# A change to a kernel

A Trainium2 kernel in raw Bass. Each change is traced through the code before it is run; then its result is given, and at the end why.

## The inputs

From the reference program:

~~~python
D_MODEL = 2048
BATCH = 1
SEQ = 1024
DEPTH = 1
DEC_BATCH = 1
DEC_SEQ = 32
PAST_LEN = 512
CHUNK = 64
HEAD_DIM = 64
MIX_WIDTH = D_MODEL
N_HEADS_TOTAL = MIX_WIDTH // HEAD_DIM
H_A = 3 * N_HEADS_TOTAL // 8
H_B = 3 * N_HEADS_TOTAL // 8
H_B_KV = H_B // 3
H_C = N_HEADS_TOTAL - H_A - H_B
W_A = H_A * HEAD_DIM
W_B = H_B * HEAD_DIM
KV_B = H_B_KV * HEAD_DIM
W_C = H_C * HEAD_DIM
SB_BLOCK = 128
WINDOW = 128
B_PREV_CHUNKS = WINDOW // CHUNK
C_PREV_CHUNKS = 8
C_REACH = C_PREV_CHUNKS * CHUNK
REL_CLIP = 128
NORM_EPS = 1e-6
MASK_VALUE = -1e30
SPLIT_SIZES = (W_A, W_A, W_A, W_A, W_B, KV_B, KV_B, W_B, W_C, W_C, W_C, W_C)
D_IN = sum(SPLIT_SIZES)
kernel_name = 'hybrid_streaming_sb_swa_chunkband_step'
_drawn_inputs = setup_inputs
def setup_inputs(seed: int = 0) -> dict:
    key = jax.random.key(seed)
    ks = jax.random.split(key, 14)
    lb, lc = min(WINDOW, PAST_LEN), min(C_REACH, PAST_LEN)
    f32 = jnp.float32
    return {
        'x_prompt': jax.random.normal(ks[0], (BATCH, SEQ, D_MODEL), f32),
        'x_sample': jax.random.normal(ks[1], (DEC_BATCH, DEC_SEQ, D_MODEL), f32),
        'cache_a_k': jax.random.normal(ks[2], (DEPTH, DEC_BATCH, PAST_LEN, H_A, HEAD_DIM), f32),
        'cache_a_v': jax.random.normal(ks[3], (DEPTH, DEC_BATCH, PAST_LEN, H_A, HEAD_DIM), f32),
        'cache_b_k': jax.random.normal(ks[4], (DEPTH, DEC_BATCH, lb, H_B_KV, HEAD_DIM), f32),
        'cache_b_v': jax.random.normal(ks[5], (DEPTH, DEC_BATCH, lb, H_B_KV, HEAD_DIM), f32),
        'cache_c_k': jax.random.normal(ks[6], (DEPTH, DEC_BATCH, lc, H_C, HEAD_DIM), f32),
        'cache_c_v': jax.random.normal(ks[7], (DEPTH, DEC_BATCH, lc, H_C, HEAD_DIM), f32),
        'norm_pre': 1.0 + 0.1 * jax.random.normal(ks[8], (DEPTH, D_MODEL), f32),
        'norm_post': 1.0 + 0.1 * jax.random.normal(ks[9], (DEPTH, D_MODEL), f32),
        'w_in': jax.random.normal(ks[10], (DEPTH, D_MODEL, D_IN), f32) * D_MODEL ** -0.5,
        'w_out': jax.random.normal(ks[11], (DEPTH, MIX_WIDTH, D_MODEL), f32) * MIX_WIDTH ** -0.5,
        'attn_sinks': 0.5 * jax.random.normal(ks[12], (DEPTH, H_B), f32),
        'rel_bias': 0.1 * jax.random.normal(ks[13], (DEPTH, H_C, 2 * REL_CLIP + 1), f32),
    }
def setup_inputs(seed=0):
    import zlib
    import numpy as np
    out = dict(_drawn_inputs(seed))
    spreads = {}
    factors = {'attn_sinks': 6.947, 'rel_bias': 7.318}
    for name, (base, spread) in spreads.items():
        noise = np.random.default_rng([zlib.crc32(name.encode()), seed]).standard_normal(out[name].shape)
        drawn = base * np.exp(spread * noise) if base else spread * noise
        out[name] = jnp.asarray(drawn.astype(out[name].dtype))
    for name, factor in factors.items():
        out[name] = (out[name] * factor).astype(out[name].dtype)
    return out
~~~

## The kernel

This version passes the check below. Parts that the changes do not touch are left out, as marked.

~~~python
from contextlib import ExitStack
import concourse.bass as bass
import numpy as np
from concourse import mybir
F32, F32R, BF16 = mybir.dt.float32, mybir.dt.float32r, mybir.dt.bfloat16
ALU, ACT, AX = mybir.AluOpType, mybir.ActivationFunctionType, mybir.AxisListType
P = 128
D = 2048
KT = D // P
SEQ, DEC, PAST = 1024, 32, 512
TOK = SEQ + DEC
GROUPS = 3
GN = TOK // GROUPS
DH = 64
# ... lines 15 to 22 left out
NEG = -1e30
E_CAP = 2.0 ** 60
A_Q, A_K, A_V, A_G = 0, W_A, 2 * W_A, 3 * W_A
B_Q = 4 * W_A
B_K, B_V, B_G = B_Q + W_B, B_Q + W_B + KV_B, B_Q + W_B + 2 * KV_B
C_Q = B_G + W_B
C_K, C_V, C_G = C_Q + W_C, C_Q + 2 * W_C, C_Q + 3 * W_C
# ... lines 30 to 36 stand in the diff
NEW_KV = [u == 0 or KV[u] != KV[u - 1] for u in range(NU)]
SIDE = [(REP * i + r) % 2 for _, i, r in UNITS]
def tile_table():
    tiles, first = [("k", 0), ("v", 0), ("q", 0)], []
    for u, (kind, i, r) in enumerate(UNITS):
        first.append(len(tiles))
        tiles.append(("g", u))
        if u + 1 < NU:
            if NEW_KV[u + 1]:
                tiles += [("k", u + 1), ("v", u + 1)]
            tiles.append(("q", u + 1))
    return tiles, first
TILE, FIRST = tile_table()
TILES = len(TILE)
TILE_OF = {t: n for n, t in enumerate(TILE)}
HALVED = [what in "qg" and UNITS[u][0] == "b" for what, u in TILE]
# ... lines 53 to 59 stand in the diff
STEPS = {"a": len(A_STEPS), "c": TT + 1, "b": TT + 1}
STEP0 = [sum(STEPS[UNITS[v][0]] for v in range(u)) for u in range(NU + 1)]
HEADS = 2 * (TT + 1)
PV_OF = {"a": len(A_STEPS), "c": TT + 1, "b": TT + 1}
PV0 = [sum(PV_OF[UNITS[v][0]] for v in range(u)) for u in range(NU + 1)]
BAND0 = [STEP0[u] - STEP0[NA] for u in range(NU + 1)]
HEAD0 = [HEADS * (u - NA) for u in range(NU + 1)]
B0 = NA + NC
A_GROUP_END, BAND_GROUP_END = (7, 11, 12), (3, 7, 8)
def step_starts(u):
    kind, i, r = UNITS[u]
    n = STEPS[kind]
    begin, end = {"a": (0, 48), "c": (5 if i == 0 else 2, 47)}.get(kind, (0, SLOT_LEN[u]))
    if (kind, i, r) == ("b", 0, 0):
# ... lines 74 to 95 stand in the diff
    return group_end_at(u, 2)
ALL_STARTS = [s for u in range(NU) for s in START[u]]
def before_next_step(at):
    earlier, later = [s for s in ALL_STARTS if s < at + 1.2], [s for s in ALL_STARTS if s >= at + 1.2]
    if earlier:
        at = max(at, earlier[-1] + 4.0)
    return later[0] - 1.2 if later and later[0] < at + 6 else at
TURNS = {}
for u in range(NU):
    if NEW_KV[u]:
        at = {n: 12 * TILE_OF[n, u] + 0.6 for n in "kv"}
        TURNS["keys", u] = before_next_step(at["k"])
        TURNS["values", u] = before_next_step(at["v"])
        TURNS["rows", u] = before_next_step(TURNS["values", u] + 1.5)
        TURNS["cache", u] = before_next_step(SLOT[u] + 9)
USES = sorted([(START[u][i], (u, i)) for u in range(NU) for i in range(STEPS[UNITS[u][0]])] + [(at, k) for k, at in TURNS.items()])
SINGLE_STARTS = [s for u in range(NU) if UNITS[u][0] != "c" for s in START[u]]
# ... lines 113 to 119 left out
def pe_plan():
    plan = [(float(t), "product", t // 12 + 1, t % 12) for t in range(TICKS)]
    for u in range(NU):
        kind = UNITS[u][0]
        for i in range(STEPS[kind]):
            plan += [(START[u][i], "scores", u, i), (turn_at(u, i), "turn", u, i)]
        plan += [(values_at(u, n), "values", u, n) for n in range(PV_OF[kind])]
    plan += [(at, "turn_" + what, u, 0) for (what, u), at in TURNS.items()]
    return sorted(plan, key=lambda e: e[0])
def piece_at(T, q):
    return 12 * (T - 2) + 3 * q + 3.0
def act_plan():
    plan = [(piece_at(T, q) + 3.4, "hi", T, q) for T in range(1, TILES) for q in range(4)]
    for u in range(NU):
        kind = UNITS[u][0]
        for i in range(STEPS[kind]):
            s, w = START[u][i], turn_at(u, i)
            if kind == "a":
                plan += [(s + 0.7, "exp", u, i), (s + 1.7, "ln", u, i), (w - 0.9, "weights", u, i)]
# ... lines 139 to 145 stand in the diff
    return sorted(plan, key=lambda e: e[0])
def gate_at(u):
    return SLOT[u] + 14.0
def bias_at(u):
    kind, i, r = UNITS[u]
    if kind == "c":
        return unit_end_at(u - 1) + 0.3 if i == 0 else START[u - 1][-1] + 1.6
    if i == 0 and r < 2:
        return unit_end_at(NA + NC - 1) + 0.3 + 0.1 * r
    return START[u - 2][-1] + 1.2
def dve_plan():
    plan = [(piece_at(T, q) + 4.2, "lo", T, q) for T in range(1, TILES) for q in range(4)]
    plan += [(12 * (T - 1) + 9.9 + g, "out", T, g) for T in range(TILES) for g in range(GROUPS)]
    for u in range(NU):
        kind = UNITS[u][0]
        for i in range(STEPS[kind]):
            s = START[u][i]
            if kind == "a":
                plan += [(s + 1.2, "cap", u, i), (s + 2.3, "stick", u, i)]
            else:
# ... lines 166 to 176 stand in the diff
    for u in range(NU):
        if NEW_KV[u]:
            plan += [(TURNS["keys", u] + 1.6, "store_keys", u, 0), (TURNS["values", u] + 1.6, "store_values", u, 0),
                     (TURNS["rows", u] + 1.4, "store_rows", u, 0),
                     (SLOT[u] + 3.0, "cache_keys", u, 0), (SLOT[u] + 4.0, "cache_values", u, 0)]
        if UNITS[u][0] != "a":
            plan.append((bias_at(u), "bias", u, 0))
        plan.append((unit_end_at(u) + 1.6, "store_mixed", u, 0))
    return sorted(plan, key=lambda e: e[0])
# ... lines 186 to 194 left out
def build(nc, x_prompt, x_sample, cache_a_k, cache_a_v, cache_b_k, cache_b_v, cache_c_k, cache_c_v,
# ... lines 196 to 198 left out
    with ctx:
        ORIGIN, FLOATS = 16512, 53060
        ctx.enter_context(nc.sbuf_tensor("whole", [P, FLOATS], F32))
        at = [0]
        def place(name, shape, dt, floats, offset=None):
            if offset is None:
                offset = at[0]
                at[0] += floats
                assert at[0] <= FLOATS, at[0]
            return nc.alloc_sbuf_tensor_at(name, shape, dt, offset=ORIGIN + 4 * offset)
        def sem(name):
            return ctx.enter_context(nc.semaphore(name))
        ACT_N = KT * TOK
        act_hi_t = place("act_hi", [P, ACT_N + P - DEC], F32R, ACT_N + P - DEC)
        act_lo_t = place("act_lo", [P, ACT_N + P - DEC], F32R, ACT_N + P - DEC)
        act_hi = act_hi_t[:, 0:ACT_N].rearrange("p (k t) -> p k t", k=KT)
        act_lo = act_lo_t[:, 0:ACT_N].rearrange("p (k t) -> p k t", k=KT)
        res_hi = place("res_hi", [P, KT, TOK], F32, 0, 0)
        res_lo = place("res_lo", [P, KT, TOK], F32, 0, ACT_N + P - DEC)
        ring0 = at[0]
        w_raw = place("w_raw", [P, RING, PIECE], F32, RING * PIECE)
        w_lo = place("w_lo", [P, RING, PIECE], F32R, 0, ring0)
        w_hi = place("w_hi", [P, RING, PIECE], F32R, RING * PIECE)
        mask_c = place("mask_c", [P, 512], F32, 512)
# ... lines 223 to 229 stand in the diff
        arena = place("arena", [P, 13892], F32, 13892)
        kT = [arena[:, TOK * i:TOK * i + TOK] for i in (0, 1)]
        qT, gT, tmp = (arena[:, TOK * i:TOK * i + TOK] for i in (2, 3, 4))
        v_nat = [arena[:, 5280 + 1152 * i:6432 + 1152 * i].rearrange("p (b c) -> p b c", b=9) for i in (0, 1)]
        k_nat = arena[:, 7584:8736].rearrange("p (b c) -> p b c", b=9)
        kc = arena[:, 7584:8096].rearrange("p (b c) -> p b c", b=4)
        kcT = arena[:, 8736:9248]
        vc = arena[:, 9248:9760].rearrange("p (b c) -> p b c", b=4)
# ... lines 238 to 246 left out
        oT = work[:, 3076:3076 + TOK]
# ... lines 248 to 262 left out
        ps = ctx.enter_context(nc.psum_tensor("ps", [P, 8 * 512], F32))
        def bank(b, n=512, r=P, c=0):
            return ps[0:r, 512 * b + c:512 * b + c + n]
# ... lines 266 to 273 left out
        O_BANK = 7
        mixed_d = nc.dram_tensor("mixed_scratch", (D, TOK), F32, kind="Internal").ap()
        ext_d = nc.dram_tensor("rel_ext", (H_C, 384), F32, kind="Internal")
        toep_d = nc.dram_tensor("rel_toeplitz", (H_C, P, 2 * P), F32, kind="Internal").ap()
        x_in = [sem(f"x_in{i}") for i in range(3)]
        gain_in = sem("gain_in")
        x_sq, x_var, x_std, x_rstd, x_norm = (sem(n) for n in ("x_sq", "x_var", "x_std", "x_rstd", "x_norm"))
        xt_done, x_hi, x_lo = sem("xt_done"), sem("x_hi"), sem("x_lo")
        consts, zeroed = sem("consts"), sem("zeroed")
        rel_in, ext_made, ext_out, toep_out = sem("rel_in"), sem("ext_made"), sem("ext_out"), sem("toep_out")
        raw_in = [sem(f"raw_in{i}") for i in range(RING)]
        hi_made, lo_made, piece_used = sem("hi_made"), sem("lo_made"), sem("piece_used")
        proj_done, proj_out = sem("proj_done"), sem("proj_out")
        kc_in, vc_in = sem("kc_in"), sem("vc_in")
        k_stored, v_stored, cache_moved = sem("k_stored"), sem("v_stored"), sem("cache_moved")
        z_ready = sem("z_ready")
        set_free = [sem("set_free0"), sem("set_free1")]
        e_ready, e_capped, l_ready, sp_ready, sum_ready, t_ready, w_ready, carry_ready = (
# ... lines 292 to 298 stand in the diff
        mixed_in = [sem(f"mixed_in{i}") for i in range(len(MIXED_LOADS))]
        mx_hi, mx_lo = sem("mx_hi"), sem("mx_lo")
        post_in = [sem("post_in0"), sem("post_in1")]
        y_done, y_sq, y_out = sem("y_done"), sem("y_sq"), sem("y_out")
        yv_sum, yv_var, yv_std, yv_rstd = (sem(n) for n in ("yv_sum", "yv_var", "yv_std", "yv_rstd"))
        res_in = [sem("res_in0"), sem("res_in1")]
        late_res_in = [sem(f"late_res_in{i}") for i in range(5)]
        fin_made, y_stored, late_stored = sem("fin_made"), sem("y_stored"), sem("late_stored")
# ... lines 307 to 309 left out
        PARTS_OUT = {"a": ((PAST, SEQ), (0, PAST), (SEQ, TOK)), "c": ((0, PAST), (PAST, SEQ), (SEQ, TOK))}
# ... lines 311 to 325 left out
        def rows_of(t):
            return P if t < TT else DEC
        def blocks_of(u, m):
            kind = UNITS[u][0]
            if m < TT:
                n = m + 1 if kind == "a" else min(m + 1, 2 if kind == "b" else 5)
                return [(None, m + 1 - n + c, P) for c in range(n)]
            return [(c, None, P) for c in range(1 if kind == "b" else 4)] + [(None, TT, DEC)]
# ... lines 334 to 346 left out
        def units_of(kv):
            return [u for u in range(NU) if KV[u] == kv]
        def half_of(j, half):
# ... lines 350 to 352 left out
            if tt < TT:
# ... lines 354 to 357 left out
        def _(sp):
# ... lines 359 to 378 left out
            def store_prompt(u, which):
# ... lines 380 to 382 left out
                sp.dma_start(outputs_of(u, which)[0][0, 0].rearrange("(b p) h d -> p b (h d)", p=P)[:, :, P * i:P * i + P],
                             src[:, (SEQ - keep) // P:8, :]).then_inc(s, 16)
# ... lines 385 to 410 left out
            def store_mixed(u):
                kind, i, r = UNITS[u]
                sp.wait_ge(mix_made, mix_no(u, 2))
# ... lines 414 to 416 left out
                for s, row in enumerate(rows):
                    sp.dma_start(mixed_d[row:row + n, :], gT[n * s:n * s + n, :]).then_inc(mix_stored, 16)
# ... lines 419 to 434 left out
            sp.wait_ge(x_lo, 4 * (TT + 1))
            sp.wait_ge(toep_out, 16)
            for _, what, u, n in sp_plan():
                if what == "piece":
                    in_piece(u, n)
                elif what == "store_keys":
                    wait_turned(sp, ("keys", u))
# ... lines 442 to 449 left out
                elif what == "cache_keys":
                    sp.wait_ge(k_stored, 32 * (KV[u] + 1))
# ... lines 452 to 503 left out
            sp.wait_ge(mix_stored, STORED[NU - 3])
# ... lines 505 to 508 left out
            sp.wait_ge(mix_stored, STORED[NU - 2])
            mixed_load(3)
            store_mixed(NU - 1)
            sp.wait_ge(mix_stored, STORED[NU - 1])
# ... lines 513 to 525 left out
            for j, tt in enumerate(TOKSETS[1]):
                for half in (0, 1):
                    c = slice(1024 * half, 1024 * half + 1024)
                    sp.wait_ge(fin_made, 2 * tt + half + 1)
                    if tt < TT:
# ... lines 531 to 534 left out
        def _(pe):
            mm = nc.tensor.matmul
            def x_tile(t):
                rows = rows_of(t)
                for g in range(4):
# ... lines 540 to 542 left out
                    for c in range(4):
                        last = nc.tensor.transpose(bank(X + g, rows, P, rows * c),
# ... lines 545 to 547 left out
            def product(g, q):
                for kk in range(4):
# ... lines 550 to 552 left out
                    mm(bank(g, GN), wh, ah, start=(k == 0), stop=False)
                    mm(bank(g, GN), wh, al, start=False, stop=False)
                    last = mm(bank(g, GN), wl, ah, start=False, stop=(k == KT - 1))
                return last
            def project(T, n):
# ... lines 558 to 560 left out
                if q == 0:
                    pe.wait_ge(proj_out, 3 * (T - 1) + g + 1)
# ... lines 563 to 580 left out
            def operands_in(u):
                pe.wait_ge(proj_out, 3 * TILE_OF["q", u] + 3)
            def cached_keys_in(u):
                u0 = units_of(KV[u])[0]
                wait_turned(pe, ("cache", u0))
            def values_in(u):
                u0 = units_of(KV[u])[0]
                wait_turned(pe, ("values", u0))
            def cached_values_in(u):
                u0 = units_of(KV[u])[0]
                wait_turned(pe, ("rows", u0))
                pe.wait_ge(vc_in, 16 * (KV[u] + 1))
            def stick_scores(u, i):
                m, k0, w = A_STEPS[i]
# ... lines 595 to 614 stand in the diff
                nb, nc_keys = (2, P) if UNITS[u][0] == "b" else (5, PAST)
                if m == TT:
                    cached_keys_in(u)
                    parts = [(kcT, 0, nc_keys, 0), (keys, SEQ, DEC, nc_keys)]
                else:
                    nk = P * min(m + 1, nb)
                    k0 = P * (m + 1) - nk
                    parts = [(keys, k0 + c, min(512, nk - c), c) for c in range(0, nk, 512)]
                rows = rows_of(m)
                for src, k0, w, c in parts:
                    for h in range(2):
                        hp = slice(DH * h, DH * h + DH)
                        last = mm(bank(head_bank(u, m, h), w, rows, c), qT[hp, P * m:P * m + rows], src[hp, k0:k0 + w],
                                  start=(c % 512 == 0), stop=True, skip_group_check=True)
                        if c == parts[-1][3] and (h or UNITS[u][0] == "c"):
                            last.then_inc(z_ready, 1)
            def stick_turn(u, i):
                m, k0, w = A_STEPS[i]
                zb, s = z_bank((u, i)), stick[(STEP0[u] + i) % 2]
                if m < TT:
                    for h in range(2):
                        for c in range(w // P):
                            last = nc.tensor.transpose(bank(zb + h, P, P, P * c), s[:, w * h + P * c:w * h + P * c + P], ident[:, :])
                else:
                    r = 2 * DEC
                    for c in range(4):
                        nc.tensor.transpose(bank(zb, r, P, r * c), s[0:r, P * c:P * c + P], ident[0:r, 0:r])
                    last = nc.tensor.transpose(bank(zb, r, DEC, r * 4), s[0:r, PAST:PAST + DEC], ident[0:r, 0:r])
                last.then_inc(wt_done, 1)
            def band_turn(u, m):
                rows = rows_of(m)
                for h in range(2):
                    pe.wait_ge(p_normed, head_no(u, 2 * m + h))
                    p = b_s[(STEP0[u] + m) % 2][:, h, :] if UNITS[u][0] == "b" else c_s[h]
                    for n, (_, _, keys) in enumerate(blocks_of(u, m)):
                        last = nc.tensor.transpose(bank(head_bank(u, m, h), rows, keys, rows * n), p[0:rows, P * n:P * n + keys],
                                                   ident[0:rows, 0:rows])
                last.then_inc(wt_done, 1)
# ... lines 653 to 659 stand in the diff
                if n == (0 if k == 0 else ends[k - 1] + 1) and 3 * u + k:
                    last_u, last_k = divmod(3 * u + k - 1, 3)
                    if last_u < B0:
                        pe.wait_ge(mix_made, mix_no(last_u, last_k))
                    else:
                        pe.wait_ge(o_kept, kept_no(last_u, last_k))
            def stick_values(u, i):
                m, k0, w = A_STEPS[i]
                wt = stick_wt[(STEP0[u] + i) % 2]
# ... lines 669 to 671 left out
                if m < TT:
                    c = P * (m % 4)
                    n = w // P
                    for b in range(n):
                        for h in range(2):
                            hp = slice(DH * h, DH * h + DH)
                            last = mm(ps[hp, 512 * O_BANK + c:512 * O_BANK + c + P], v_nat[KV[u] % 2][:, k0 // P + b, hp],
                                      wt[:, w * h + P * b:w * h + P * b + P],
                                      start=(b == 0 and k0 + w == P * (m + 1)), stop=(b == n - 1 and k0 == 0),
                                      skip_group_check=True)
                else:
                    cached_values_in(u)
                    blks = blocks_of(u, m)
                    for b, blk in enumerate(blks):
# ... lines 686 to 692 stand in the diff
                kind = UNITS[u][0]
                o_free(u, m)
                if m == 0:
                    values_in(u)
                if m == TT:
                    cached_values_in(u)
                rows, blks = rows_of(m), blocks_of(u, m)
                c = P * (m % 4)
                for b, blk in enumerate(blks):
                    for h in range(2):
# ... lines 703 to 709 stand in the diff
                for n in range(8):
                    last = nc.tensor.transpose(bank(zb + n // 4, P, P, P * (n % 4)), src[:, P * n:P * n + P], ident[:, :])
                last.then_inc(z_ready, 1)
            pe.wait_ge(consts, CONSTS)
            for t in range(TT + 1):
                x_tile(t)
# ... lines 716 to 718 left out
            for _, what, u, n in pe_plan():
# ... lines 720 to 740 left out
                elif what == "turn_keys":
                    set_ready(("keys", u))
                    pe.wait_ge(proj_out, 3 * TILE_OF["k", u] + 3)
                    turn_blocks(z_bank(("keys", u)), kT[KV[u] % 2])
                elif what == "turn_values":
                    set_ready(("values", u))
                    pe.wait_ge(proj_out, 3 * TILE_OF["v", u] + 3)
                    turn_blocks(z_bank(("values", u)), tmp)
                elif what == "turn_rows":
                    set_ready(("rows", u))
                    pe.wait_ge(proj_out, 3 * TILE_OF["v", u] + 3)
                    zb = z_bank(("rows", u))
                    nc.tensor.transpose(bank(zb, P, DEC), kT[KV[u] % 2][:, SEQ:TOK], ident[:, :])
                    nc.tensor.transpose(bank(zb, P, DEC, P), tmp[:, SEQ:TOK], ident[:, :]).then_inc(z_ready, 1)
                elif what == "turn_cache":
                    set_ready(("cache", u))
                    pe.wait_ge(kc_in, 16 * (KV[u] + 1))
                    zb = z_bank(("cache", u))
                    for b in range(cache_blocks(u)):
                        last = nc.tensor.transpose(bank(zb, P, P, P * b), kc[:, b, :], ident[:, :])
                    last.then_inc(z_ready, 1)
            pe.wait_ge(o_kept, kept_no(NU - 1, 2))
            pe.wait_ge(proj_out, 3 * TILES)
            def out_mm(c, pos, j):
# ... lines 765 to 769 left out
                t0 = TOK * k + P * TOKSETS[g][j]
                th, tl = act_hi_t[:, t0:t0 + P], act_lo_t[:, t0:t0 + P]
                mm(bank(s % 8), th, w_hi[:, slot, :], start=(pos == 0), stop=False)
                mm(bank(s % 8), th, w_lo[:, slot, :], start=False, stop=False)
                last = mm(bank(s % 8), tl, w_hi[:, slot, :], start=False, stop=(pos == KT - 1))
# ... lines 775 to 793 left out
        def _(act):
            fn = nc.scalar.activation
            def x_std_of(t):
                rows = rows_of(t)
                act.wait_ge(x_in[t % 3], 16 * (t // 3 + 1))
                fn(squares_x[0:rows, :], x_t[t % 3][0:rows, :], ACT.Square, accum_out=ssq[0:rows, t:t + 1]).then_inc(x_sq, 1)
                act.wait_ge(x_var, t + 1)
                fn(std_x[0:rows, t % 3:t % 3 + 1], var[0:rows, t:t + 1], ACT.Sqrt).then_inc(x_std, 1)
            def x_high(t):
                rows = rows_of(t)
                for g in range(4):
                    act.wait_ge(xt_done, 4 * t + g + 1)
                    fn(act_hi[:, 4 * g:4 * g + 4, P * t:P * t + rows],
                       bank(X + g, 4 * rows).rearrange("p (k t) -> p k t", k=4), ACT.Copy).then_inc(x_hi, 1)
            def high(T, q):
                act.wait_ge(raw_in[q], RAW[T])
                fn(w_hi[:, q, :], w_raw[:, q, :], ACT.Copy).then_inc(hi_made, 1)
# ... lines 811 to 824 left out
            def z_view(u, i):
                m, k0, w = A_STEPS[i]
                zb = z_bank((u, i))
                if m < TT:
                    return ps[:, 512 * zb:512 * zb + 1024].rearrange("p (h k) -> p h k", h=2)[:, :, 0:w]
                return ps[0:2 * DEC, 512 * zb:512 * zb + w]
            def turned_out(u, i):
                kind = UNITS[u][0]
                key = (u, i)
                zb = z_bank(key)
                act.wait_ge(wt_done, step_no(u, i))
                if kind == "a":
                    m, k0, w = A_STEPS[i]
                    wt = stick_wt[(STEP0[u] + i) % 2]
                    if STEP0[u] + i >= 2:
                        act.wait_ge(pv_done, STEP0[u] + i - 1)
                    if m < TT:
                        last = fn(stick_view(wt, u, i), z_view(u, i), ACT.Copy)
                    else:
                        r = 2 * DEC
                        fn(wt[:, 0:4 * r], bank(zb, 4 * r), ACT.Copy)
                        last = fn(wt[0:DEC, 4 * r:5 * r], bank(zb, r, DEC, 4 * r), ACT.Copy)
                elif kind == "c":
                    if PV0[u] + i:
                        act.wait_ge(pv_done, PV0[u] + i)
                    for h in range(2):
                        zh = head_bank(u, i, h)
                        if i < TT:
                            nk = P * len(blocks_of(u, i))
                            last = fn(c_pt[h][:, 0:nk], bank(zh, nk), ACT.Copy)
                        else:
                            fn(c_pt[h][:, 0:4 * DEC], bank(zh, 4 * DEC), ACT.Copy)
                            last = fn(c_pt[h][0:DEC, 4 * DEC:5 * DEC], bank(zh, DEC, DEC, 4 * DEC), ACT.Copy)
                        if h == 0:
                            last.then_inc(set_free[0], 1)
                else:
                    m = i
                    act.wait_ge(pv_done, PV0[u] + m - 1)
                    pt = b_pt[(PV0[u] + m) % 2].rearrange("p (h k) -> p h k", h=2)
                    z = ps[:, 512 * zb:512 * zb + 1024].rearrange("p (h k) -> p h k", h=2)
                    if m < TT:
                        nk = P * len(blocks_of(u, m))
                        last = fn(pt[:, :, 0:nk], z[:, :, 0:nk], ACT.Copy)
                    else:
                        fn(pt[:, :, 0:DEC], z[:, :, 0:DEC], ACT.Copy)
                        last = fn(pt[0:DEC, :, DEC:2 * DEC], z[0:DEC, :, DEC:2 * DEC], ACT.Copy)
                last.then_inc(set_free[SETS[key][-1]], 1)
            def softmax(u, i):
# ... lines 873 to 876 left out
                for h in range(2):
# ... lines 878 to 880 left out
                    fn(s, s, ACT.Exp, bias=neg_max[0:rows, t:t + 1], scale=-1.0,
                       accum_out=row_sum[0:rows, t:t + 1]).then_inc(p_exp, 1)
            for _, what, u, n in act_plan():
# ... lines 884 to 886 left out
                elif what == "exp":
# ... lines 888 to 890 left out
                    fn(stick_view(stick[(STEP0[u] + n) % 2], u, n), z_view(u, n), ACT.Exp).then_inc(e_ready, 1)
                elif what == "ln":
                    act.wait_ge(e_capped, step_no(u, n))
                    e = stick_view(stick[(STEP0[u] + n) % 2], u, n)
                    fn(e, e, ACT.Ln, bias=1.0).then_inc(l_ready, 1)
                elif what == "weights":
                    act.wait_ge(t_ready, step_no(u, n))
                    e = stick_view(stick[(STEP0[u] + n) % 2], u, n)
                    fn(e, e, ACT.Exp).then_inc(w_ready, 1)
                elif what == "softmax":
                    softmax(u, n)
# ... lines 902 to 909 stand in the diff
                    if u > B0:
                        act.wait_ge(mix_made, mix_no(u - 1, 2))
                    fn(oT[:, a:b], bank(O_BANK, b - a), ACT.Copy).then_inc(o_kept, 1)
                elif what == "keys":
                    act.wait_ge(z_ready, Z_COUNT[key])
                    if KV[u]:
                        act.wait_ge(k_stored, 32 * KV[u])
                    fn(k_nat[:, 0:8, :], ps[:, 512 * z_bank(key):512 * z_bank(key) + 1024].rearrange("p (b c) -> p b c", b=8),
                       ACT.Copy).then_inc(set_free[SETS[key][0]], 1)
                elif what == "values":
                    act.wait_ge(z_ready, Z_COUNT[key])
                    if KV[u] >= 2:
                        act.wait_ge(v_stored, 32 * (KV[u] - 1))
                        act.wait_ge(pv_done, PV0[units_of(KV[u] - 2)[-1] + 1])
                    fn(v_nat[KV[u] % 2][:, 0:8, :], ps[:, 512 * z_bank(key):512 * z_bank(key) + 1024].rearrange("p (b c) -> p b c", b=8),
                       ACT.Copy).then_inc(set_free[SETS[key][0]], 1)
                elif what == "rows":
                    act.wait_ge(z_ready, Z_COUNT[key])
                    if KV[u]:
                        act.wait_ge(k_stored, 32 * KV[u])
                    if KV[u] >= 2:
                        act.wait_ge(v_stored, 32 * (KV[u] - 1))
                    fn(k_nat[0:DEC, 8, :], bank(z_bank(key), P, DEC), ACT.Copy)
                    fn(v_nat[KV[u] % 2][0:DEC, 8, :], bank(z_bank(key), P, DEC, P), ACT.Copy).then_inc(set_free[SETS[key][0]], 1)
                elif what == "cache":
                    act.wait_ge(z_ready, Z_COUNT[key])
                    n_keys = P * cache_blocks(u)
                    fn(kcT[:, 0:n_keys], bank(z_bank(key), n_keys), ACT.Copy).then_inc(set_free[SETS[key][0]], 1)
            def out_high(c, pos):
                pc = P3 + KT * c + pos
                act.wait_ge(raw_in[pc % RING], RAW[TILES - 1] + 16 * (pc // 4 - TILES + 1))
                fn(w_hi[:, pc % RING, :], w_raw[:, pc % RING, :], ACT.Copy).then_inc(hi_made, 1)
            def mixed_hi(pos):
                k = KORD[pos]
                act.wait_ge(mixed_in[LOAD_OF[k]], 16)
                fn(act_hi[:, k, :], act_lo[:, k, :].bitcast(F32), ACT.Copy).then_inc(mx_hi, 1)
            def std_of(tt):
                rows = rows_of(tt)
                act.wait_ge(yv_var, tt + 1)
                fn(std_y[0:rows, tt:tt + 1], var_y[0:rows, tt:tt + 1], ACT.Sqrt).then_inc(yv_std, 1)
            def squares(c, j):
# ... lines 951 to 954 left out
                fn(y[0:rows, j, PIECE * n:PIECE * n + PIECE], bank(s % 8, 512, rows), ACT.Square,
# ... lines 956 to 988 left out
        def _(dve):
            v = nc.vector
            v.memset(act_hi_t[:, ACT_N:].bitcast(F32), 0.0)
            v.memset(act_lo_t[:, ACT_N:].bitcast(F32), 0.0).then_inc(zeroed, 1)
            v.memset(qbd[:, :], 0.0).then_inc(zeroed, 1)
# ... lines 994 to 997 left out
            def refined_rstd(r, var_, s, n):
                t = newton[0:r.shape[0], :]
                v.reciprocal(r, r).then_inc(s, 1)
                dve.wait_ge(s, 4 * n + 1)
                v.scalar_tensor_tensor(t, r, var_, r, ALU.mult, ALU.mult).then_inc(s, 1)
                dve.wait_ge(s, 4 * n + 2)
                v.tensor_scalar(t, t, -0.5, 1.5, ALU.mult, ALU.add).then_inc(s, 1)
                dve.wait_ge(s, 4 * n + 3)
                v.tensor_tensor(r, r, t, ALU.mult).then_inc(s, 1)
                dve.wait_ge(s, 4 * n + 4)
            def x_scale(t):
# ... lines 1009 to 1011 left out
                v.tensor_scalar(var_, ssq[0:rows, t:t + 1], 1.0 / D, EPS, ALU.mult, ALU.add).then_inc(x_var, 1)
                dve.wait_ge(x_std, t + 1)
                refined_rstd(r, var_, x_rstd, t)
                v.scalar_tensor_tensor(x_t[t % 3][0:rows, :], x_t[t % 3][0:rows, :], r, pre_gain[0:rows, :],
                                       ALU.mult, ALU.mult).then_inc(x_norm, 1)
            def x_low(t):
                rows = rows_of(t)
                for g in range(4):
                    dve.wait_ge(x_hi, 4 * t + g + 1)
                    v.tensor_tensor(act_lo[:, 4 * g:4 * g + 4, P * t:P * t + rows],
                                    bank(X + g, 4 * rows).rearrange("p (k t) -> p k t", k=4),
# ... lines 1023 to 1029 left out
            for t in range(TT + 1):
                if t < TT:
# ... lines 1032 to 1036 left out
            def tile_out(T, g):
                what, u = TILE[T]
                dst = {"k": kT[KV[u] % 2], "v": tmp, "q": qT, "g": gT}[what]
                d = dst[:, GN * g:GN * g + GN]
                if what == "g" and g == 0:
                    if u:
                        dve.wait_ge(mix_stored, STORED[u - 1])
                dve.wait_ge(proj_done, 3 * T + g + 1)
                if what != "q":
                    v.tensor_copy(d, bank(g, GN)).then_inc(proj_out, 1)
                    return
                if g == 2 and UNITS[u][0] == "a":
                    if u == 0:
                        dve.wait_ge(zeroed, 2)
                    for h in range(2):
                        hp = slice(DH * h, DH * h + DH)
# ... lines 1053 to 1070 stand in the diff
                    return
                a, b = PARTS_OUT[kind][k]
                dve.wait_ge(pv_done, pv_no(u, (A_GROUP_END if kind == "a" else BAND_GROUP_END)[k]))
                v.tensor_tensor(gT[:, a:b], bank(O_BANK, b - a), gT[:, a:b], ALU.mult).then_inc(mix_made, 1)
            def stick_chain(u, i):
                m, k0, w = A_STEPS[i]
                zb, s = z_bank((u, i)), stick[(STEP0[u] + i) % 2]
                no = step_no(u, i)
                dve.wait_ge(l_ready, no)
                if m < TT:
                    z = ps[:, 512 * zb:512 * zb + 1024].rearrange("p (h k) -> p h k", h=2)[:, :, 0:w]
                    both = s[:, 0:2 * w].rearrange("p (h k) -> p h k", h=2)
                else:
                    z, both = ps[0:2 * DEC, 512 * zb:512 * zb + w], s[0:2 * DEC, 0:w]
                v.tensor_tensor(both, z, both, ALU.max).then_inc(sp_ready, 1)
                dve.wait_ge(sp_ready, no)
                first = k0 + w == P * (m + 1) or m == TT
                for h in range(2 if m < TT else 1):
                    along = s[:, w * h:w * h + w] if m < TT else both
                    along = along[:, ::-1]
                    last = v.tensor_tensor_scan(along, along, along, 0.0 if first else carry[:, 2 * (m % 2) + h:2 * (m % 2) + h + 1],
                                                ALU.add, ALU.max)
                    last.then_inc(sum_ready, 1)
                dve.wait_ge(sum_ready, 2 * no - u - (m == TT))
# ... lines 1095 to 1098 left out
            def biased(u, i):
# ... lines 1100 to 1104 left out
                a = (2 * P if kind == "b" else 5 * P) - nk if m < TT else 0
# ... lines 1106 to 1109 left out
                for h in range(2):
                    t = 2 * m + h
                    z = bank(head_bank(u, i, h), nk, rows)
                    if kind == "b":
                        s, bias, floor = b_s[(STEP0[u] + i) % 2][0:rows, h, 0:nk], b_bias[side][0:rows, h, a:a + nk], \
                            neg_sink[side][0:rows, h:h + 1]
                    else:
                        dve.wait_ge(z_ready, Z_COUNT[u, i] - 1 + h)
                        s, bias, floor = c_s[h][0:rows, 0:nk], c_bias[0:rows, h, a:a + nk], -NEG
                    v.tensor_tensor_reduce(out=s, in0=z, in1=bias, scale=-1.0, scalar=floor, op0=ALU.add, op1=ALU.min,
                                           accum_out=neg_max[0:rows, t:t + 1]).then_inc(s_biased, 1)
            def normed(u, i):
# ... lines 1122 to 1127 left out
                v.reciprocal(rden[0:rows, t0:t0 + 2], row_sum[0:rows, t0:t0 + 2]).then_inc(den_made, 1)
                dve.wait_ge(den_made, band_no(u, i))
                for h in range(2):
                    t = 2 * m + h
                    s = b_s[(STEP0[u] + i) % 2][0:rows, h, 0:nk] if kind == "b" else c_s[h][0:rows, 0:nk]
                    v.tensor_scalar(s, s, rden[0:rows, t:t + 1], None, ALU.mult).then_inc(p_normed, 1)
            def make_bias(u):
                kind, i, r = UNITS[u]
                if kind == "c":
                    dve.wait_ge(c_bias_in, 32 * i + 32)
                    if i == 0:
                        dve.wait_ge(consts, CONSTS + 3)
                    for h in (0, 1):
                        v.tensor_scalar(c_bias[:, h, 0:3 * P], mask_c[:, 0:3 * P], c_bias[:, h, 3 * P:3 * P + 1], None, ALU.add)
                        last = v.tensor_tensor(c_bias[:, h, 4 * P:5 * P], c_bias[:, h, 4 * P:5 * P], mask_c[:, 3 * P:4 * P], ALU.add)
                else:
                    dve.wait_ge(b_bias_in[SIDE[u]], 64 * ((REP * i + r) // 2 + 1))
# ... lines 1145 to 1150 stand in the diff
                elif what == "out":
                    tile_out(u, n)
                elif what == "cap":
                    dve.wait_ge(e_ready, step_no(u, n))
                    m, k0, w = A_STEPS[n]
                    s = stick[(STEP0[u] + n) % 2]
                    e = s[:, 0:2 * w] if m < TT else s[0:2 * DEC, 0:w]
                    v.tensor_scalar(e, e, E_CAP, None, ALU.min).then_inc(e_capped, 1)
                elif what == "stick":
                    stick_chain(u, n)
                elif what == "biased":
                    biased(u, n)
                elif what == "normed":
                    normed(u, n)
                elif what == "bias":
                    make_bias(u)
                elif what == "gate":
                    make_gate(u, n)
                elif what == "mix":
                    mix(u, n)
# ... lines 1171 to 1175 left out
            def with_gain(c, j):
# ... lines 1177 to 1181 left out
                v.tensor_tensor(y[0:rows, j, PIECE * n:PIECE * n + PIECE], bank(s % 8, 512, rows),
                                post_gain[c % 2][0:rows, :], ALU.mult).then_inc(y_out, 1)
            def variance(tt):
                vy = var_y[0:rows_of(tt), tt:tt + 1]
                v.tensor_reduce(vy, ssq_y[0:rows_of(tt), 4 * tt:4 * tt + 4], AX.X, ALU.add).then_inc(yv_sum, 1)
                dve.wait_ge(yv_sum, tt + 1)
                v.tensor_scalar(vy, vy, 1.0 / D, EPS, ALU.mult, ALU.add).then_inc(yv_var, 1)
# ... lines 1189 to 1191 left out
            def finish(j, half):
# ... lines 1193 to 1195 left out
                cols = slice(1024 * half, 1024 * half + 1024)
                dve.wait_ge(y_out, TILES_BEFORE[NCH - 1] + j + 1)
                dve.wait_ge(res_in[half], 16 * (j + 1))
                v.scalar_tensor_tensor(y[:, j, cols], y[:, j, cols], std_y[:, tt:tt + 1], x_res[half], ALU.mult, ALU.add).then_inc(fin_made, 1)
            def finish_late(j):
# ... lines 1201 to 1204 left out
                for half in (0, 1):
                    o, r = half_of(j, half)
                    v.scalar_tensor_tensor(o, o, std_y[0:rows_of(tt), tt:tt + 1], r, ALU.mult, ALU.add).then_inc(fin_made, 1)
# ... lines 1208 to 1237 left out
        def _(pool):
# ... lines 1239 to 1241 left out
            gp.memset(ident_b[:, :], 0.0).then_inc(consts, 1)
            gp.memset(mask_b[:, :], NEG).then_inc(consts, 1)
            gp.memset(mask_s[:, :], NEG).then_inc(consts, 1)
# ... lines 1245 to 1288 left out
def kernel(**inputs):
# ... lines 1290 to 1293 left out
    for name in _INS + ['alibi']:
        a = alibi_table() if name == 'alibi' else np.ascontiguousarray(inputs[name])
        arrays[f"in_{name}_dram"] = a
        args.append(nc.dram_tensor(f"in_{name}_dram", a.shape, mybir.dt.from_np(a.dtype), kind="ExternalInput").ap())
    for i, shape in enumerate(_OUTS):
        args.append(nc.dram_tensor(f"out_{i}_dram", shape, F32, kind="ExternalOutput").ap())
# ... lines 1300 to 1302 left out
~~~

## The check

Each version is built for the chip and then run in the instruction-level simulator with its race detector on. The run must end, and the outputs must be finite and agree with the reference within bounds. A version can fail by a data race, a semaphore race, a deadlock, NaN or inf, wrong values, a read of memory that it has not written, or a refusal by the build. The simulator fills memory that was never written with NaN and refuses most reads of bytes that still belong to an earlier tile. The race detector takes semaphore waits and drains, with what follows from them, as order. Queue order serves between TensorE's matmuls and transposes, except in the row-tile case below; on another engine it does not order a compute instruction's write after an earlier compute instruction's read, whatever the distance. It also counts as data races, when nothing orders them, two engines on one PSUM bank and 32-partition quadrant, reads included; two matmuls from different row tiles of one tiling mode into one bank and quadrant; and two Pool instructions in which different Q7 cores both read or both write the same 16 partitions, the cores being counted from each operand's start partition. A wait on an engine's compute instruction covers its earlier compute instructions. Most reads of SBUF or PSUM bytes last written under another tensor's name are refused, padding included.

## Change 1, to the kernel above

~~~diff
--- before.py
+++ after.py
@@ -30,7 +30,6 @@
 PIECE = 512
 RING = 4
 TT = SEQ // P
-GATE_PARTS = 8
 UNITS = [("a", i, 0) for i in range(NA)] + [("c", c, 0) for c in range(NC)] + [("b", b, r) for b in range(NB) for r in range(REP)]
 NU = len(UNITS)
 KV = [{"a": i, "c": NA + i, "b": NA + NC + i}[kind] for kind, i, _ in UNITS]
@@ -53,7 +52,7 @@
 RAW = [16 * sum(1 + HALVED[t] for t in range(T + 1)) for T in range(TILES)]
 TICKS = 12 * (TILES - 1)
 SLOT = [12 * (FIRST[u] - 1) for u in range(NU)]
-SLOT_LEN = [b - a for a, b in zip(SLOT, SLOT[1:] + [TICKS + 12])]
+SLOT_LEN = [b - a for a, b in zip(SLOT, SLOT[1:] + [TICKS + 1])]
 STORED = [16 * sum(1 + (UNITS[v][0] == "b") for v in range(u + 1)) for u in range(NU)]
 A_STEPS = [s for m in range(4, TT) for s in ((m, PAST, P * (m - 3)), (m, 0, PAST))]
 A_STEPS += [(m, 0, P * (m + 1)) for m in range(4)] + [(TT, 0, PAST + DEC)]
@@ -74,22 +73,28 @@
         begin = 6
     return [SLOT[u] + begin + (end - begin) * x // n + 0.5 for x in range(n)]
 START = [step_starts(u) for u in range(NU)]
+def next_start(u, i):
+    if i < len(START[u]):
+        return START[u][i]
+    if UNITS[u][0] == "b" and u + 1 < NU:
+        return START[u + 1][i - len(START[u])]
+    return START[u][-1] + 1.4 * (i + 1 - len(START[u]))
 def turn_at(u, i):
     kind = UNITS[u][0]
     if kind != "b":
         return START[u][i] + {"a": 5, "c": 3}[kind]
-    return START[u][i + 1] + 0.01 if i + 1 < STEPS[kind] else START[u][i] + 3
+    return next_start(u, i + 1) + 0.01
 def values_at(u, n):
     kind = UNITS[u][0]
     if kind == "a":
         if n + 2 < STEPS["a"]:
-            return START[u][n + 2] + 0.02
+            return START[u][n + 2] - 0.02
         if UNITS[u + 1][0] == "a":
-            return START[u + 1][n + 2 - STEPS["a"]] + 0.02
+            return START[u + 1][n + 2 - STEPS["a"]] - 0.02
         return START[u][n] + 7
     if kind == "c":
-        return START[u][n + 1] + 0.02 if n < TT else START[u][n] + 4
-    return START[u][n + 2] + 0.02 if n + 2 < STEPS[kind] else START[u][STEPS[kind] - 1] + 3 * (n + 3 - STEPS[kind])
+        return START[u][n + 1] - 0.02 if n < TT else START[u][n] + 4
+    return next_start(u, n + 2) - 0.02
 def group_end_at(u, k):
     return values_at(u, (A_GROUP_END if UNITS[u][0] == "a" else BAND_GROUP_END)[k])
 def unit_end_at(u):
@@ -139,7 +144,7 @@
             else:
                 plan.append((s + 1.3, "softmax", u, i))
             plan.append((w + 0.5, "turned", u, i))
-        plan.append((gate_at(u) - 0.7, "gate", u, 0))
+        plan += [(gate_at(u) - 0.7 + 1.2 * n, "gate", u, n) for n in range(3)]
         if kind == "b":
             plan += [(group_end_at(u, k) + 0.6, "keep", u, k) for k in range(3)]
     plan += [(at + 0.6, what, u, 0) for (what, u), at in TURNS.items()]
@@ -166,11 +171,11 @@
                 plan += [(s + 0.7, "biased", u, i), (s + 2.0, "normed", u, i)]
         if kind != "a":
             plan.append((START[u][0] + 0.3, "bias", u, 0))
-        plan += [(gate_at(u) + 0.9 * c, "gate", u, c) for c in range(GATE_PARTS)]
+        plan += [(gate_at(u) - 0.1 + 1.2 * n, "gate", u, n) for n in range(3)]
         if kind != "b":
             plan += [(group_end_at(u, k) + 0.6, "mix", u, k) for k in range(3)]
         else:
-            plan.append((max(unit_end_at(u), gate_at(u) + 0.9 * GATE_PARTS) + 0.9, "mix", u, 0))
+            plan.append((max(unit_end_at(u), gate_at(u) + 2.3) + 0.9, "mix", u, 0))
     return sorted(plan, key=lambda e: e[0])
 def sp_plan():
     plan = [(piece_at(T, q), "piece", T, q) for T in range(1, TILES) for q in range(4)]
@@ -223,7 +228,7 @@
         ident = place("ident", [P, P], F32, P)
         ident_b = place("ident_b", [P, P], BF16, P // 2)
         mask_b = place("mask_b", [P, P], BF16, P // 2)
-        mask_s = place("mask_s", [2 * DEC, DEC], BF16, DEC // 2)
+        mask_s = place("mask_s", [P, DEC], BF16, DEC // 2)
         qbd = place("qbd", [P, 2 * DEC], F32, 2 * DEC)
         carry = place("carry", [P, 4], F32, 8)
         small = place("small", [P, 160], F32, 160)
@@ -292,7 +297,7 @@
             sem(n) for n in ("e_ready", "e_capped", "l_ready", "sp_ready", "sum_ready", "t_ready", "w_ready", "carry_ready"))
         s_biased, p_exp, den_made, p_normed = (sem(n) for n in ("s_biased", "p_exp", "den_made", "p_normed"))
         wt_done, pv_done = sem("wt_done"), sem("pv_done")
-        gate_exp, gate_made, mix_made, mix_stored = sem("gate_exp"), sem("gate_made"), sem("mix_made"), sem("mix_stored")
+        gate_exp, gate_capped, gate_ln, gate_sum, gate_sig, gate_made, mix_made, mix_stored = sem("gate_exp"), sem("gate_capped"), sem("gate_ln"), sem("gate_sum"), sem("gate_sig"), sem("gate_made"), sem("mix_made"), sem("mix_stored")
         o_kept = sem("o_kept")
         c_bias_in, b_bias_in = sem("c_bias_in"), [sem("b_bias_in0"), sem("b_bias_in1")]
         bias_made = sem("bias_made")
@@ -595,20 +600,18 @@
                 zb, keys = z_bank((u, i)), kT[KV[u] % 2]
                 if m < TT:
                     diagonal = k0 + w == P * (m + 1)
+                    if diagonal:
+                        for h in range(2):
+                            mm(bank(zb + h, P, P, w - P), ident_b[:, :], mask_b[:, :], start=True, stop=False, skip_group_check=True)
                     for h in range(2):
                         hp = slice(DH * h, DH * h + DH)
                         last = mm(bank(zb + h, w), qT[hp, P * m:P * m + P], keys[hp, k0:k0 + w],
-                                  start=True, stop=not diagonal, skip_group_check=True)
-                    if diagonal:
-                        for h in range(2):
-                            last = mm(bank(zb + h, P, P, w - P), ident_b[:, :], mask_b[:, :], start=False, stop=True,
-                                      skip_group_check=True)
+                                  start=not diagonal, stop=True, skip_group_check=True)
                 else:
                     cached_keys_in(u)
+                    mm(bank(zb + 1, DEC, 2 * DEC), ident_b[:, 0:2 * DEC], mask_s[:, :], start=True, stop=False, skip_group_check=True)
                     mm(bank(zb, PAST, 2 * DEC), qbd[:, :], kcT, start=True, stop=True, skip_group_check=True)
-                    mm(bank(zb + 1, DEC, 2 * DEC), qbd[:, :], keys[:, SEQ:TOK], start=True, stop=False, skip_group_check=True)
-                    last = mm(bank(zb + 1, DEC, 2 * DEC), ident_b[0:2 * DEC, 0:2 * DEC], mask_s[:, :], start=False, stop=True,
-                              skip_group_check=True)
+                    last = mm(bank(zb + 1, DEC, 2 * DEC), qbd[:, :], keys[:, SEQ:TOK], start=False, stop=True, skip_group_check=True)
                 last.then_inc(z_ready, 1)
             def band_scores(u, m):
                 keys = kT[KV[u] % 2]
@@ -653,7 +656,7 @@
             def value_rows(u, blk, h):
                 cached, own, keys = blk
                 hp = slice(DH * h, DH * h + DH)
-                return vc[:, cached, hp] if own is None else v_nat[KV[u] % 2][0:keys, own, hp]
+                return vc[:, cached, hp] if own is None else v_nat[KV[u] % 2][:, own, hp]
             def o_free(u, n):
                 ends = A_GROUP_END if UNITS[u][0] == "a" else BAND_GROUP_END
                 k = next(k for k in range(3) if n <= ends[k])
@@ -686,7 +689,7 @@
                         for h in range(2):
                             hp = slice(DH * h, DH * h + DH)
                             c = 2 * DEC * b + DEC * h
-                            last = mm(ps[hp, 512 * O_BANK:512 * O_BANK + DEC], value_rows(u, blk, h), wt[0:blk[2], c:c + DEC],
+                            last = mm(ps[hp, 512 * O_BANK:512 * O_BANK + DEC], value_rows(u, blk, h), wt[:, c:c + DEC],
                                       start=(b == 0), stop=(b == len(blks) - 1), skip_group_check=True)
                 last.then_inc(pv_done, 1)
             def band_values(u, m):
@@ -703,7 +706,7 @@
                         hp = slice(DH * h, DH * h + DH)
                         pt = b_pt[(PV0[u] + m) % 2][:, 256 * h:256 * h + 256] if kind == "b" else c_pt[h]
                         last = mm(ps[hp, 512 * O_BANK + c:512 * O_BANK + c + rows], value_rows(u, blk, h),
-                                  pt[0:blk[2], rows * b:rows * b + rows],
+                                  pt[:, rows * b:rows * b + rows],
                                   start=(b == 0), stop=(b == len(blks) - 1), skip_group_check=True)
                 last.then_inc(pv_done, 1)
             def turn_blocks(zb, src):
@@ -902,8 +905,15 @@
                 elif what == "turned":
                     turned_out(u, n)
                 elif what == "gate":
-                    act.wait_ge(proj_out, 3 * TILE_OF["g", u] + 3)
-                    fn(tmp, gT, ACT.Exp, scale=-1.0).then_inc(gate_exp, 1)
+                    if n == 0:
+                        act.wait_ge(proj_out, 3 * TILE_OF["g", u] + 3)
+                        fn(tmp, gT, ACT.Exp, scale=-1.0).then_inc(gate_exp, 1)
+                    elif n == 1:
+                        act.wait_ge(gate_capped, u + 1)
+                        fn(tmp, tmp, ACT.Ln, bias=1.0).then_inc(gate_ln, 1)
+                    else:
+                        act.wait_ge(gate_sum, u + 1)
+                        fn(tmp, tmp, ACT.Exp, scale=-1.0).then_inc(gate_sig, 1)
                 elif what == "keep":
                     a, b = PARTS_OUT["b"][n]
                     act.wait_ge(pv_done, pv_no(u, BAND_GROUP_END[n]))
@@ -1053,18 +1063,19 @@
                         c = 512 * g + SEQ - GN * g
                         v.tensor_scalar(qbd[hp, DEC * h:DEC * h + DEC], ps[hp, c:c + DEC], SCALE, None, ALU.mult)
                 v.tensor_scalar(d, bank(g, GN), SCALE, None, ALU.mult).then_inc(proj_out, 1)
-            def make_gate(u, c):
-                part = slice(TOK // GATE_PARTS * c, TOK // GATE_PARTS * (c + 1))
-                made = 3 * GATE_PARTS * u + 3 * c
-                dve.wait_ge(gate_exp, u + 1)
-                v.tensor_scalar(tmp[:, part], tmp[:, part], 1.0, None, ALU.add).then_inc(gate_made, 1)
-                dve.wait_ge(gate_made, made + 1)
-                v.reciprocal(tmp[:, part], tmp[:, part]).then_inc(gate_made, 1)
-                dve.wait_ge(gate_made, made + 2)
-                v.tensor_tensor(gT[:, part], gT[:, part], tmp[:, part], ALU.mult).then_inc(gate_made, 1)
+            def make_gate(u, n):
+                if n == 0:
+                    dve.wait_ge(gate_exp, u + 1)
+                    v.tensor_scalar(tmp, tmp, E_CAP, None, ALU.min).then_inc(gate_capped, 1)
+                elif n == 1:
+                    dve.wait_ge(gate_ln, u + 1)
+                    v.scalar_tensor_tensor(tmp, gT, -1.0, tmp, ALU.mult, ALU.max).then_inc(gate_sum, 1)
+                else:
+                    dve.wait_ge(gate_sig, u + 1)
+                    v.tensor_tensor(gT, gT, tmp, ALU.mult).then_inc(gate_made, 1)
             def mix(u, k):
                 kind = UNITS[u][0]
-                dve.wait_ge(gate_made, 3 * GATE_PARTS * (u + 1))
+                dve.wait_ge(gate_made, u + 1)
                 if kind == "b":
                     dve.wait_ge(o_kept, kept_no(u, 2))
                     v.tensor_tensor(gT, oT, gT, ALU.mult).then_inc(mix_made, 1)
@@ -1145,6 +1156,8 @@
                     last = v.tensor_scalar(neg_sink[SIDE[u]], sink_in[SIDE[u]], -1.0, None, ALU.mult)
                 last.then_inc(bias_made, 1)
                 dve.wait_ge(bias_made, u - NA + 1)
+            for i in (0, 1):
+                v.memset(v_nat[i][:, TT, :], 0.0).then_inc(zeroed, 1)
             for _, what, u, n in dve_plan():
                 if what == "lo":
                     low(4 * u + n)
~~~

### Trace

1. Hunks in order.
   - `GATE_PARTS` goes.
   - The last `SLOT_LEN` shrinks: `TICKS + 1`.
   - `next_start` is new. `turn_at` and `values_at` move PE entries, and band tails run into the next unit.
   - ACT and DVE gate entries become three pairs.
   - `mask_s` becomes [128, 32] bf16 in the same bytes.
   - Four gate semaphores are added.
   - `stick_scores` issues the mask matmul first, with `start=True`.
   - `value_rows`, `stick_values` and `band_values` use all 128 rows for the decode block.
   - The ACT gate becomes Exp, Ln, Exp on `tmp`.
   - `make_gate` becomes min, max, multiply, and `mix` waits `gate_made` >= u+1.
   - DVE memsets `v_nat[i][:, 8, :]`, incrementing `zeroed`.

2. Mask first, m < TT. Does `start=False` on the wide product add to stale columns? Take m=3, w=512. The mask writes columns 384..511 of bank zb+h with start. By the Trainium skill's PSUM page, that clears the bits of the whole bank in the written quadrants (all four, M=128) and sets those of 384..511. The product then overwrites 0..383 and adds on 384..511. For m=4, k0=512, w=128, the mask covers the whole product. Non-diagonal steps such as (4, 0, 512) have `start=not diagonal`, so True. The sums are right.

3. Decode step. `ident_b[:, 0:2 * DEC]` is [128, 64] and `mask_s` [128, 32], giving out [64, 32] in bank zb+1. Rows 64..127 of those identity columns are zero, and `gp.memset(mask_s[:, :], NEG)` now writes all 128 rows, so their terms are zero times a finite number. The qbd product then adds to [64, 32] where the bits are set. The `kcT` matmul between them goes to bank zb. The later Pool writes to `mask_s` are left out; `pe.wait_ge(consts, CONSTS)` precedes all of PE's work.

4. 128-row values: who wrote rows 32..127 of the weights?
   - Kind a: step 12 writes `wt[0:DEC, 256:320]`. Step 10 (m=2, w=384) has the same parity and filled 768 columns on all rows.
   - Kind c: step 7 wrote 640 columns of `c_pt`, covering 128..159.
   - Kind b: step 6 wrote 256 columns per head in the same-parity `b_pt`, covering 32..63.
   All are finite, and they meet zeros in `v_nat` rows 32..127. The ACT writes wait `pv_done` before reuse.

5. The memset of `v_nat[i][:, TT, :]`. Is ACT's later `v_nat[...][0:DEC, 8, :]` ordered after it? ACT waits `z_ready` from `turn_rows`. PE issued that after `proj_out` >= 3*TILE_OF["v",u]+3, incremented by DVE in the plan loop after the memsets, so the wait covers them. The same chain orders PE's reads. "values" writes blocks 0..7 only, so the zeros survive both buffers. `zeroed` now passes 2, but its increments all come from DVE, and `dve.wait_ge(zeroed, 2)` is still met by the first two.

6. Do these bytes (arena floats 6304..6431 and 7456..7583) alias start-up buffers? The placements are left out. DVE has waited `x_hi` up to 36 in `x_low`, which follows ACT, PE's transposes and `x_norm`, so the x-side readers are ordered. A start-up table there that is read by a DMA would not be; no printed line puts one there.

7. Gate chain for unit u. ACT waits `proj_out` and writes exp(-g) (`gate_exp` u+1). DVE caps it (`gate_capped`), ACT takes Ln(1+e) (`gate_ln`), DVE takes max(-g, ln) (`gate_sum`), ACT takes exp of the negative (`gate_sig`), DVE multiplies. Each semaphore rises once per unit and each handoff is waited. The value is g*sigmoid(g), as before. Times after SLOT[u]: ACT 13.3, 14.5, 15.7; DVE 13.9, 15.1, 16.3; the g tile is out by 11.9.

8. Is the next write of `tmp` ordered after the multiply's read, now one whole-tile instruction? The DVE queue does not order it. The v tile waits `proj_done` for its T; PE waited `proj_out` of the k tile (T-1) before that product, and DVE emitted that at about SLOT+22, after 16.3. That covers the multiply. In the next unit ACT's Exp waits a later `proj_out`. For `gT`, the stt read precedes `gate_sum`, ACT, `gate_sig` and then the write. `mix` waits `gate_made`.

9. Band pipelining, SLOT_LEN 24, gap 2.67. Turn (u,8) sits at START[u+1][0]+0.01, values (u,8) at START[u+1][1]-0.02, which is SLOT[u+1]+3.15. Keep follows at 3.75, mix at 4.05, store at 4.75, before the next g tile's out at 9.9 that waits `mix_stored`. `b_s` and `b_pt` parities continue, since STEP0 and PV0 grow by 9. Columns t=16,17 and 0,1 differ. For the KV change at unit 13, `cache_values` is planned at 4.0, after the last `vc` read is issued at 3.15; its wait is left out.

10. Can scores (u+1,0) need the set still held by (u,8)? The set choice is left out. In the passing code, kind a turned step 12 at START+5 with the next unit's first scores about 3.7 after START, so overlap across units was already served; `SINGLE_STARTS` is likewise one list across units. No TURNS entry falls between START[u][8] and START[u+1][0]: for unit 12 they fall near +25.97, +36.63 and +41.97, while step 8 starts at +43.17.

11. Last unit: gap 13/9 = 1.444. Turn i is at s+1.45, yet DVE's `normed` i is at s+2.0, a backward edge. Does it close a cycle? PE stalls about 0.55. DVE work before `normed` that needs PE work after the turn must have a lag under 0.55: `biased` lags 0.7, and `out` g=2 lags 0.9. `normed` itself needs softmax at s+1.3, before ACT's `turned` at s+1.95. Mix of unit 14 (2.82) comes after `normed` (15,0) at 2.5, and its values (1.92) precede turn (15,0) at 1.95. No cycle. The tail has values 7 at 13.44, turn 8 at 13.47, values 8 at 14.84, mix at 17.2.

12. O bank. With values moved 0.04 earlier, the next group's first values come at least one gap (1.33 or more) after the previous group's end, while mix or keep comes at +0.6. For a, turned n is at START[n]+5.5 and values at about START[n]+7.36. For c they are 3.5 and at least 4.6; its last values at +4. `o_free` waits point backward in plan time.

13. No printed line yields a fault. The riskiest new access is PE's read of `v_nat` rows 32..127, closed by the memset and by `turn_rows` waiting `proj_out`. Residual doubt lies in arena aliasing at start-up and the hidden set assignment. The forecast is a pass.

Verdict before the run: it passes the check (chance of passing: 80 in 100).

### Result

The version deadlocked.

~~~text
DeadlockException: Deadlock detected!
simulate(): machine quiescent with 37 timeline(s) still parked — deadlock:
  core 0 I-13104: parked on SemWait { wait: SyncWait { sync_type: semaphore, id: 146, ant_name: Some("p_normed"), wait_mode: sem_ge_imm, wait_value: Some(163), wait_reg: None }, receive_overhead_ns: 29 }
  core 0 I-17503: parked on SemWait { wait: SyncWait { sync_type: semaphore, id: 147, ant_name: Some("wt_done"), wait_mode: sem_ge_imm, wait_value: Some(160), wait_reg: None }, receive_overhead_ns: 4 }
  core 0 I-20758: parked on SemWait { wait: SyncWait { sync_type: semaphore, id: 157, ant_name: Some("o_kept"), wait_mode: sem
~~~

## Trying a fix

PE waits `p_normed` 163: turn (15,0), head 0. ACT waits `wt_done` 160: `turned` (15,0). The third line, cut at `o_kept`, is likely DVE in `mix` of unit 14. `step_starts` floors with `//`, so the first gap of the last unit is 1, not step 11's 1.444. After SLOT[15], values (14,8) is at 1.48, turn (15,0) 1.51, `turned` 2.01, keep (14,2) 2.08, mix 2.38 and `normed` (15,0) 2.5. Thus mix waits for keep, keep sits behind `turned`, `turned` needs the turn, and the turn needs `normed` behind mix. The change's `TICKS + 1` with `next_start` set this off. Mix must follow `normed`; its offset suffices and leaves the pipelining alone. Other band hand-overs have gap 2, mix at 3.38.

~~~diff
--- before.py
+++ after.py
@@ -176,5 +176,5 @@
             plan += [(group_end_at(u, k) + 0.6, "mix", u, k) for k in range(3)]
         else:
-            plan.append((max(unit_end_at(u), gate_at(u) + 2.3) + 0.9, "mix", u, 0))
+            plan.append((max(unit_end_at(u), gate_at(u) + 2.3) + 1.2, "mix", u, 0))
     return sorted(plan, key=lambda e: e[0])
 def sp_plan():
~~~

Mix of unit 14 moves to 2.68, after `normed` (15,0) at 2.5, so the turn, `turned`, keep and mix can follow in that order. Other band mixes move to 3.68, still before their planned stores at 4.08 and well before the g tile's writes. No count or space changes. With the floored starts, the remaining gaps of 1 give no printed cycle. A fault in the tail, which the deadlock hid, is the main risk. Chance of passing: 86 in 100.

The patched version passed the check.

The run confirms that this `mix` offset ends the deadlock; the patched version was not run on a chip. It cures the fault and gives up 0.3 ticks of earlier planning for band mixes. "Other band hand-overs have gap 2, mix at 3.38" fails for unit 11: gap 5, mix 6.38. "Other band mixes move to 3.68" also fails: unit 11's is 6.68, unit 15's 17.5. Nor do all of these mixes come before their planned stores at 4.08: unit 11's store is planned at 7.08, and unit 15's at 15.88, before its mix in both versions; the store itself waits `mix_made`. "Mix must follow `normed`" is too strict: planning `keep` (14,2) before `turned` (15,0) would also break this cycle.

## Why change 1 failed

The deciding rule comes from the code and the Trainium skill's queue statement: ACT and DVE queues are strict FIFO, so a chip would hang too (not run). A wait at the head of a queue holds every later entry, so the plan's sort order is part of the dependencies.

The passing kernel had a 24-tick last slot and put unit 14's last values at 3.5, keep at 4.1 and mix at 4.4, after `normed` (15,0) at 2.5 and `turned` (15,0) at 3.01.

The trace in hindsight. Step 11 went wrong: it did not read `//` in the printed `(end - begin) * x // n + 0.5`. It did see `normed` planned after the turn, and it set the mix of unit 14 against `normed` (15,0), but with the mix at 2.82 where the code gives 2.38, so their order came out reversed. It never set `turned` against `keep` (14,2). Its stall of 0.55 is also wrong: where the floored gap is 1, the turn is at s+1.01 and `normed` trails it by 0.99, so the lags of 0.7 and 0.9 do not clear it. Its tail values are 12.88, 12.91 and 14.28, though mix at 17.2 stands for the failing version.

Step 9 has the same error: where the next slot has 24 ticks, values (u,8) sit at 2.48, keep at 3.08, mix at 3.38 and store at 4.08. Step 10 is unfloored too: step 8 of unit 12 starts at +42.5, not +43.17, and the key, value and row turns of unit 13 fall at +25.3, +41.3 and +47.3. So its "No TURNS entry falls between" is false: the row turn lies between `START[12][8]` at +42.5 and `START[13][0]` at +48.5. The patched version keeps that order, so it is not the fault. Its 3.7 for kind a is 4.0. Step 12's least gaps are smaller: 1 in the last slot and 3.98 for kind c; its "about START[n]+7.36" for kind a runs from 6.98 to 7.98. Step 13's "No printed line yields a fault" is false, since the cycle lies in the printed plan and waits. Listing the PE, ACT and DVE entries just after `SLOT[15]` from the floored `START[15]`, and following their waits, would have shown the cycle before the run.

To carry over. When a change compresses a slot or moves entries in a time-sorted plan with fixed offsets, compute the entries with the code's own integer arithmetic. Then sort each engine's queue around the unit boundary and follow every wait for a cycle.
